# A change to a kernel

A Trainium2 kernel in raw Bass. Each change is traced through the code before it is run; then its result is given, and at the end why.

## The inputs

From the reference program:

~~~python
D_MODEL = 1024
BATCH = 1
SEQ = 256
DEPTH = 2
GRID_W = 64
CTX_LEN = 256
N_MIXERS = 2
EXPAND = 2
E_HY = EXPAND * D_MODEL
FILTER_EMB = 33
FILTER_WIDTH = 64
DECAY_TARGET = 1e-2
FAST_DECAY_PCT = 0.3
SLOW_DECAY_PCT = 1.5
MAX_DECAY = math.log(DECAY_TARGET) / FAST_DECAY_PCT
MIN_DECAY = math.log(DECAY_TARGET) / SLOW_DECAY_PCT
HEAD_DIM = 128
N_HEADS = (EXPAND * D_MODEL) // HEAD_DIM
N_KV = N_HEADS // 4
GROUP = N_HEADS // N_KV
QD = N_HEADS * HEAD_DIM
KVD = N_KV * HEAD_DIM
ROPE_AXIS_DIM = HEAD_DIM // 2
ROPE_THETA = 10000.0
Q_BLOCK = 128
EPS = 1e-6
W_LRU = D_MODEL // 2
LRU_BLOCKS = 8
LRU_C = 8.0
CONV_K = 4
SSM_HEAD_DIM = 64
SSM_D_INNER = D_MODEL
SSM_HEADS = SSM_D_INNER // SSM_HEAD_DIM
SSM_GROUPS = 2
SSM_STATE = 128
SSM_CHUNK = 128
SSM_CONV_CH = SSM_D_INNER + 2 * SSM_GROUPS * SSM_STATE
ATTN_HEAD_DIM = 64
ATTN_Q_HEADS = (D_MODEL // 2) // ATTN_HEAD_DIM
ATTN_KV_HEADS = 2
WINDOW = 128
ATTN_BLOCK = WINDOW
IN_COLS = sum(_SEG)
PEER_HEADS = 8
def setup_inputs(seed=0):
    out = dict(first_inputs(seed))
    for name, value in second_inputs(seed + 1).items():
        if name != "x":
            out[name + "_2"] = value
    return out
def setup_inputs(seed=0):
    import zlib
    import numpy as np
    out = dict(_drawn_inputs(seed))
    spreads = {}
    factors = {'hy_conv_b': 3.066,
     'hy_fb1': 6.618,
     'hy_fb2': 5.535,
     'hy_fb3': 4.985,
     'hy_freq': 4.307,
     'at_q_g': 7.492,
     'at_k_g': 8.0,
     'rg_conv_b_2': 3.534,
     'rg_ba_2': 64.0,
     'rg_bx_2': 47.316,
     'ssm_conv_b_2': 4.157,
     'ssm_d_2': 6.722,
     'ssm_norm_g_2': 5.216,
     'attn_sinks_2': 8.0}
    for name, (base, spread) in spreads.items():
        noise = np.random.default_rng([zlib.crc32(name.encode()), seed]).standard_normal(out[name].shape)
        drawn = base * np.exp(spread * noise) if base else spread * noise
        out[name] = __import__('jax').numpy.asarray(drawn.astype(out[name].dtype))
    for name, factor in factors.items():
        out[name] = (out[name] * factor).astype(out[name].dtype)
    return out
~~~

## The kernel

This version passes the check below. Parts that the changes do not touch are left out, as marked.

~~~python
from contextlib import ExitStack
import numpy as np
import concourse.bass as bass
from concourse import mybir
ALU = mybir.AluOpType
ACT = mybir.ActivationFunctionType
AX_X = mybir.AxisListType.X
F32 = mybir.dt.float32
F32R = mybir.dt.float32r
U32 = mybir.dt.uint32
P = 128
D = 1024
T = 256
T2 = 2 * T
KT = D // P
DEPTH = 2
CHUNK = 2048
UNITS = 4
UNIT = CHUNK // UNITS
RING = 4
E_HY = 2 * D
ADA_EARLY, ADA_LATE = 8, 16
CT = E_HY // P
HEADS, KV_HEADS = 16, 4
LRU_T, XBC_T, Z_T, Q_T = 4, 12, 8, 4
SSM_HEADS, SSM_GROUPS = 16, 2
PEER_HEADS, NKEYS, TOPK = 8, 128, 16
ROWS = 2 * PEER_HEADS
TOP = 16
BLOCKS = NKEYS
EARLY, MID = 32, 8
KEPT = MID + EARLY
MAIN = BLOCKS - KEPT
ALPHA = (2 * DEPTH) ** 0.25
SPLIT_FROM = 11
# ... lines 36 to 42 stand in the diff
LAYER = [("rg_w", 16), ("rg_b", 4), ("ba", 4), ("bx", 4), ("lam", 4), ("ssm_w", 48), ("ssm_b", 12),
         ("dt_bias", 1), ("a_log", 1), ("ssm_d", 8), ("ssm_g", 8), ("ln1_g", 8), ("ln1_b", 8), ("ln2_g", 8),
         ("ln2_b", 8), ("sinks", 8)]
WIDE = [("w_dt", 128), ("keys", 256), ("rg_wax", 1024), ("amask", 2 * T)]
def columns(table):
    at, out = 0, {}
    for name, n in table:
        out[name] = (at, n)
        at += n
    return out, at
class Uses:
    def __init__(self, n):
        self.n, self.base = n, 0
    def at(self, off, i=0, per=0):
        k = self.base + off
        return k % self.n, (k // self.n + i * (per // self.n) if per else k // self.n)
def program(nc, A, out):
    ctx = ExitStack()
    with ctx:
        def sb(name, shape, dt=F32):
            return ctx.enter_context(nc.sbuf_tensor(name, shape, dt))
        def sem(name):
            return ctx.enter_context(nc.semaphore(name))
        def sems(name, n):
            return [sem(f"{name}{i}") for i in range(n)]
# ... lines 68 to 79 left out
        ident, ones, iota = C["ident"], C["ones"], C["iota"]
# ... lines 81 to 95 left out
            def take(self, *shape):
                n = int(np.prod(shape))
                ap = self.mem[:, self.at:self.at + n]
                self.at += n
                assert self.at <= ARENA, self.at
                if len(shape) == 2:
                    ap = ap.rearrange("p (a b) -> p a b", a=shape[0])
                if len(shape) == 3:
                    ap = ap.rearrange("p (a b c) -> p a b c", a=shape[0], b=shape[1])
                if len(shape) == 4:
                    ap = ap.rearrange("p (a b c d) -> p a b c d", a=shape[0], b=shape[1], c=shape[2])
                return ap
        def view(ap, a):
            return ap.rearrange("p (a b) -> p a b", a=a)
        bank = [ctx.enter_context(nc.psum_tensor(f"bank{b}", [P, 512], F32)) for b in range(8)]
        H1_R = view(arena_r("h1_r", 0, 2 * KT * T2)[:, :], 2 * KT)
        H1_HI, H1_LO = H1_R[:, 0:KT, :], H1_R[:, KT:, :]
        c1 = Carve(2 * KT * T2)
        YG_AT = c1.at
        YG = c1.take(CT, T2)
        YG_HI = H1_R
        YG_LO = view(arena_r("yg_r", YG_AT, CT * T2)[:, :], CT)
        hyc_at, hyc_n = columns(HYC)
        hyc_t = c1.take(hyc_n)
        HC = {k: hyc_t[:, a:a + m] for k, (a, m) in hyc_at.items()}
# ... lines 121 to 127 stand in the diff
        PR4_AT = c1.at
        PR4 = c1.take(4, 512)
        CX = c1.take(3, 512)
        U = c1.take(512)
        FOLD = c1.take(2, 2, P)
        ZS1 = c1.take(512)
        YT = c1.take(2, 512)
        HSIN = c1.take(T)
        LATE = c1.take(KT, 256)
        end1 = c1.at
        ADAROW = arena[:, YG_AT:YG_AT + ADA_EARLY * 256].rearrange("p (n c) -> p n c", n=ADA_EARLY)
        HF = Carve(YG_AT + 2 * 3072).take(4, T)
        keep = BLOCKS * T + 2 * UNITS * UNIT
        KEEP1 = arena[:, keep:keep + P]
        SILC = arena[:, keep + P:keep + 3 * P].rearrange("p (k s) -> p k s", s=32)
        LROW = arena[:, keep + 3 * P:keep + 5 * P]
        assert keep + 5 * P <= ARENA - VEC
        adac = KEEP1[:, 0:96].rearrange("p (l n s) -> p l n s", l=2, n=24)
        adag = KEEP1[:, 96:128].rearrange("p (l k s) -> p l k s", l=2, k=8)
        SQ1 = arena[:, 0:KT * T2].rearrange("p (k t) -> p k t", k=KT)
        RS1 = KB
        TM1 = Carve(PR4_AT).take(KT, T2)
        SQT, SQACC = TM1[:, 0:2, :], TM1[:, 2, :]
        assert PR4_AT + KT * T2 <= BLOCKS * T
# ... lines 152 to 172 left out
        OG_LO, OG_HI = view(og_r[:, 0:HEADS * T], HEADS), view(og_r[:, HEADS * T:2 * HEADS * T], HEADS)
# ... lines 174 to 196 left out
        MH_HI = view(arena_r("mh_hi", BLOCKS * T + 2 * UNITS * UNIT, KT * T)[:, :], KT)
        MH_LO = view(arena_r("mh_lo", RG_AT, KT * T)[:, :], KT)
        end3 = c3.at
        MIX_LO = view(arena_r("mix_lo", MIX_AT, 16 * T)[:, :], 16)
        MIX_HI = view(arena_r("mix_hi", PRJ_AT, 16 * T)[:, :], 16)
        YS = SQ
        XN = view(Carve().take(2 * D), 2)
# ... lines 204 to 219 left out
        IDW = arena_r("ident_r", BLOCKS * T + 2 * UNITS * UNIT, 3 * P)
# ... lines 221 to 228 left out
        NEAR = view(wide_t[:, 0:2 * P], 2)
# ... lines 230 to 252 left out
        X = view(res[:, :], KT)
        h = view(res[:, 0:KT * T], KT)
        tmp = view(res[:, KT * T:], KT)
        h_hi = view(res_r[:, KT * T:], KT)
        YQ = tmp
        h_lo2 = view(res_r[:, 0:KT * T], KT)
# ... lines 259 to 275 left out
        ada_rows = sem("ada_rows")
# ... lines 277 to 282 left out
        z_in, hyc_in = sem("z_in"), sem("hyc_in")
# ... lines 284 to 291 left out
        def wide(ap, axis, n):
            shape = list(ap.shape)
            shape.insert(axis, n)
            return ap.unsqueeze(axis).to_broadcast(shape)
# ... lines 296 to 363 left out
        def lo_quarter(v, name, i, j, q, n, buf, last):
            v.wait_ge(split_hi, n + 1)
            v.tensor_tensor(SPLIT[:, buf, 1, :], raw_quarter(name, i, j, q), SPLIT[:, buf, 0, :].bitcast(F32),
                            ALU.subtract).then_inc(split_lo, 1)
            if last:
                v.drain().then_inc(chunk_done[slot_of(name, i, j)[0]], 1)
        def split_activations(v, src, hi, lo):
# ... lines 371 to 374 left out
            for k in range(2):
                v.tensor_tensor(lo[:, k * n:(k + 1) * n, :], src[:, k * n:(k + 1) * n, :],
                                hi[:, k * n:(k + 1) * n, :].bitcast(F32), ALU.subtract)
# ... lines 378 to 385 left out
        def parts_vector(v, src, hi, lo, base):
            for q in range(UNITS):
                v.wait_ge(part_hi, base + q + 1)
                v.tensor_tensor(piece(lo, q), piece(src, q), piece(hi, q).bitcast(F32), ALU.subtract).then_inc(part_lo, 1)
# ... lines 390 to 408 left out
        def ahead(e, n, work, drain, started=False):
# ... lines 410 to 447 left out
        def ada_cols_of(pe, ap, row):
            for n in range(2):
                mm = pe.matmul(ap[:, 2 * n:2 * n + 2], row[:, n * P:(n + 1) * P], C["sel"], start=True, stop=True)
# ... lines 451 to 463 left out
        def ada_bias(v, ap, src, at, n):
            return v.tensor_tensor(ap.rearrange("p (n s) -> p n s", s=2), src.rearrange("p (n s) -> p n s", s=2),
                                   wide(V1["ada_b"][:, at:at + n], 2, 2), ALU.add)
        def ada_scale(v, l, a, b):
            v.scalar_tensor_tensor(adag[:, l, a:b], adac[:, l, 8 + a:8 + b], 1.0,
                                   wide(V1["norm_g"][:, 8 * l + a:8 * l + b], 2, 2), ALU.add, ALU.mult)
# ... lines 470 to 520 left out
        def scaled(v, p):
            q = slice(2 * p, 2 * p + 2)
            v.tensor_tensor(TM1[:, q, :], X[:, q, :], wide(RS1, 1, 2), ALU.mult)
# ... lines 524 to 530 left out
        def rms_lo(v, l, p):
            q = slice(2 * p, 2 * p + 2)
            v.wait_ge(part_hi, rms_parts(l) + p + 1)
            v.tensor_tensor(H1_LO[:, q, :], TM1[:, q, :], H1_HI[:, q, :].bitcast(F32), ALU.subtract).then_inc(part_lo, 1)
# ... lines 535 to 554 left out
        def sums_tensor(pe, half):
            for k in range(4 * half, 4 * half + 4):
                pe.wait_ge(sq_ready, k + 1)
                mm = pe.matmul(bank[3][:, :], ones, SQ1[:, k, :], start=(k == 0), stop=(k == KT - 1))
            if half:
                mm.then_inc(ss_ready, 1)
        def sums1_tensor(pe):
            pe.wait_ge(acc_ready, KT - 2)
            pe.matmul(bank[3][:, :], ones, SQACC, start=True, stop=False)
            pe.wait_ge(sq_ready, 2 * KT)
            pe.matmul(bank[3][:, :], ones, SQT[:, 1, :], start=False, stop=True).then_inc(ss_ready, 1)
# ... lines 566 to 579 left out
        def filter_tensor(pe, q):
# ... lines 581 to 584 left out
            rhs = HC["z"][0:33, :] if q == 0 else HF[0:64, 2, :]
            if q:
                pe.wait_ge(f_sin, q)
            pe.matmul(bank[4][0:64, 0:T], V1["fw"][0:rows, 64 * q:64 * q + 64], rhs,
                      start=True, stop=True).then_inc(f_mm, 1)
        def filter_vector(v, q):
            a, n = HF[0:64, 0, :], HF[0:64, 1, :]
            v.wait_ge(f_mm, q + 1)
            v.tensor_scalar(a, bank[4][0:64, 0:T], V1["fb"][0:64, q:q + 1], V1["freq"][0:64, :], ALU.add, ALU.mult)
            v.drain()
            v.tensor_scalar(n, a, 1.0 / TWO_PI, MAGIC, ALU.mult, ALU.add)
            v.drain()
            v.tensor_scalar(n, n, MAGIC, None, ALU.subtract)
            v.drain()
            v.scalar_tensor_tensor(a, n, -PI_A, a, ALU.mult, ALU.add)
            v.drain()
            v.scalar_tensor_tensor(a, n, -PI_B, a, ALU.mult, ALU.add)
            v.drain()
            v.tensor_scalar(a, a, PI_MAX, -PI_MAX, ALU.min, ALU.max).then_inc(f_arg, 1)
        def filter_scalar(act):
            for q in range(3):
                act.wait_ge(f_arg, q + 1)
                act.activation(HSIN[0:64, :] if q == 2 else HF[0:64, 2, :], HF[0:64, 0, :], ACT.Sin).then_inc(f_sin, 1)
        kf_done = sem("kf_done")
# ... lines 609 to 614 stand in the diff
        t_done = sem("t_done")
        ut_ready = sem("ut_ready")
        udft_done = sem("udft_done")
        uspec_free = sem("uspec_free")
        y_ready = sem("y_ready")
        inv_done = sem("inv_done")
        zs_ready = sem("zs_ready")
        yg_done = sem("yg_done")
        def hyena_tiles(e, head, tail, back, first=None):
            (first or head)(0, 0)
            with e.Fori(0, CT // 2 - 1) as i:
                for j in range(2):
                    tail(i, j)
                    head(i + (j + 1) // 2, (j + 1) % 2)
                    back(i, j)
            i = CT // 2 - 1
            tail(i, 0)
            head(i, 1)
            back(i, 0)
            tail(i, 1)
            back(i, 1)
        def hyena_sync(sp, w_src, dec_src, w4_src):
            with sp.Fori(0, CT // 2) as i:
                for j in range(2):
# ... lines 639 to 648 left out
                    k = (q % 2) * (UNIT // P) + m
                    if parts is not None and k % 2 == 0:
                        pe.wait_ge(part_lo, parts + k // 2 + 1)
                    w = slice(m * P, (m + 1) * P)
                    mm = mm3(pe, bank[t][:, 0:width], SPLIT[:, q, 0, w], SPLIT[:, q, 1, w], H1_HI[:, k, 0:width],
                             H1_LO[:, k, 0:width], k == 0, k == KT - 1)
                mm.then_inc(unit_used, 1)
        def wait_tile(e, name, i, j, t):
            e.wait_ge(unit_used, unit_of(name, i, UNITS * j + 2 * t + 1) + 1 + UNITS)
        def hyena_tensor(pe):
            def head(i, j, parts=None):
                c = 2 * i + j
                pe.wait_ge(kb_ready, c + 2)
                pe.wait_ge(dec_landed[j], 32 * (i + 1))
                pe.wait_ge(late_used, c + 1)
                for tt in range(2):
                    mm = pe.matmul(bank[2][:, tt * 256:(tt + 1) * 256], HSIN[0:64, tt * P:(tt + 1) * P],
                                   DEC[0:64, j, 512:], start=True, stop=True)
                mm.then_inc(kf_done, 1)
                tile_product3(pe, "hy_in", i, 2 * j, 0, T2, parts)
                tile_product3(pe, "hy_in", i, 2 * j, 1, T2)
            def tail(i, j):
                c = 2 * i + j
                pe.wait_ge(hyc_in, 16)
# ... lines 673 to 693 stand in the diff
                tile_product3(pe, "hy_in", i, 2 * j + 1, 0, T2)
                pe.wait_ge(ada_rows, ADA_EARLY + c + 1)
                ada_cols_of(pe, bank[2][:, 256:260], LROW).then_inc(ada_cols, 1)
                pe.wait_ge(u_ready, c + 1)
                pe.wait_ge(yg_done, c + 1)
                for g in range(4):
                    mm = pe.transpose(bank[5][:, g * P:(g + 1) * P], FOLD[:, g // 2, g % 2, :], ident)
                mm.then_inc(t_done, 1)
                tile_product3(pe, "hy_in", i, 2 * j + 1, 1, T2)
                pe.wait_ge(ut_ready, c + 1)
                pe.wait_ge(uspec_free, c + 1)
                for part, (m, b) in enumerate((("fre", 6), ("fim", 7))):
                    for f in range(2):
                        mm = pe.matmul(bank[b][:, f * 256:(f + 1) * 256], HC[m][:, f * P:(f + 1) * P],
                                       UT[:, part * 256:(part + 1) * 256], start=True, stop=True)
                mm.then_inc(udft_done, 1)
            def back(i, j):
                c = 2 * i + j
                pe.wait_ge(y_ready, c + 1)
                for part, m in enumerate(("ire", "iim")):
                    for s in range(2):
                        for f in range(2):
                            mm = pe.matmul(bank[5][:, (2 * part + s) * P:(2 * part + s + 1) * P],
                                           PR4[:, 2 * part, f * 256 + s * P:f * 256 + (s + 1) * P],
                                           HC[m][:, f * P:(f + 1) * P], start=(f == 0), stop=(f == 1))
                mm.then_inc(inv_done, 1)
            hyena_tiles(pe, head, tail, back, first=lambda i, j: head(i, j, rms_parts(0)))
        def hyena_scalar(act):
            act.sem_inc(kspec_ready, 1)
            def hi(i, j, part):
                for q in (2 * part, 2 * part + 1):
                    hi_quarter(act, "hy_in", i, j, q, unit_of("hy_in", i, UNITS * j + q), q)
            hi(0, 0, 1)
            with act.Fori(0, CT // 2) as i:
# ... lines 728 to 734 stand in the diff
                    act.activation(KSPEC[:, 0:3, :], view(bank[3][:, 0:3 * P], 3), ACT.Copy)
                    act.activation(KSPEC[:, 3:5, :], view(bank[4][:, 0:2 * P], 2), ACT.Copy)
                    act.activation(KNORM[:, 0:1], bank[4][:, 2 * P:2 * P + 1], ACT.Copy).then_inc(kspec_ready, 1)
                    hi(i, 2 * j + 1, 1)
                    act.wait_ge(late_done, c + 2)
                    act.activation(LROW, bank[2][:, 0:256], ACT.Copy).then_inc(ada_rows, 1)
                    act.wait_ge(t_done, c + 1)
                    act.activation(UT, bank[5][:, :], ACT.Copy).then_inc(ut_ready, 1)
                    hi(i, 2 * j + 2, 0)
                    wait_tile(act, "hy_in", i, 2 * j + 1, 1)
                    act.wait_ge(yg_done, c + 1)
                    act.activation(ZS1, bank[1][:, :], ACT.Silu).then_inc(bank_free[1], 1)
                    act.drain().then_inc(zs_ready, 1)
                    hi(i, 2 * j + 2, 1)
        def two(ap):
            return ap.rearrange("p (s t) -> p s t", s=2)
        def hyena_vector(v):
            v.sem_inc(uspec_free, 1)
            v.sem_inc(yg_done, 1)
            v.sem_inc(late_used, 1)
            conv_w = V1["conv_w"].rearrange("p (c q k) -> p c q k", c=CT, q=3)
            conv_b = V1["conv_b"].rearrange("p (c q) -> p c q", c=CT)
            def conv(c, q, src):
                o, s = two(CX[:, q, :]), two(src)
                v.tensor_scalar(o, s, conv_w[:, c, q, 1:2], conv_b[:, c, q:q + 1], ALU.mult, ALU.add)
                v.drain()
                v.scalar_tensor_tensor(o[:, :, 1:T], s[:, :, 0:T - 1], conv_w[:, c, q, 0:1], o[:, :, 1:T],
                                       ALU.mult, ALU.add)
                v.drain()
                return v.scalar_tensor_tensor(o[:, :, 0:T - 1], s[:, :, 1:T], conv_w[:, c, q, 2:3], o[:, :, 0:T - 1],
                                              ALU.mult, ALU.add)
            def lo(i, j, part):
                for q in (2 * part, 2 * part + 1):
                    lo_quarter(v, "hy_in", i, j, q, unit_of("hy_in", i, UNITS * j + q), q, q == UNITS - 1)
            lo(0, 0, 1)
            def head(i, j):
                c = 2 * i + j
                v.wait_ge(kf_done, c + 1)
                v.wait_ge(dec_landed[j], 32 * (i + 1))
                v.tensor_tensor(KB, bank[2][:, :], DEC[:, j, 0:512], ALU.mult).then_inc(kb_ready, 1)
# ... lines 775 to 785 stand in the diff
                v.tensor_tensor(U, CX[:, 0, :], CX[:, 1, :], ALU.mult)
                v.drain()
                u = two(U)
                v.tensor_tensor(FOLD[:, 0], u[:, :, 0:P], u[:, :, T - 1:P - 1:-1], ALU.add)
                v.tensor_tensor(FOLD[:, 1], u[:, :, 0:P], u[:, :, T - 1:P - 1:-1], ALU.subtract).then_inc(u_ready, 1)
            def tail(i, j):
                c = 2 * i + j
                lo(i, 2 * j + 1, 1)
                wait_tile(v, "hy_in", i, 2 * j + 1, 0)
                conv(c, 2, bank[0][:, :]).then_inc(bank_free[0], 1)
                lo(i, 2 * j + 2, 0)
                v.wait_ge(ada_cols, ADA_EARLY + c + 1)
                late = KEEP1[:, 4 * ADA_EARLY:96].rearrange("p (c n) -> p c n", c=ADA_LATE)
                bias = V1["ada_b"][:, 2 * ADA_EARLY:48].rearrange("p (c n) -> p c n", c=ADA_LATE)
                v.tensor_tensor(late[:, c, :].rearrange("p (n s) -> p n s", s=2),
                                bank[2][:, 256:260].rearrange("p (n s) -> p n s", s=2), wide(bias[:, c, :], 2, 2),
                                ALU.add).then_inc(late_used, 1)
                v.wait_ge(kspec_ready, c + 2)
                v.reciprocal(KNORM[:, 1:2], KNORM[:, 0:1])
                v.drain()
                v.tensor_scalar(KNORM[:, 2:3], KNORM[:, 1:2], -1.0, None, ALU.mult)
                v.tensor_scalar(YT[:, 0, :], U, col(V1["hy_d"], c), None, ALU.mult)
                lo(i, 2 * j + 2, 1)
                v.wait_ge(udft_done, c + 1)
# ... lines 810 to 820 stand in the diff
            def back(i, j):
                c = 2 * i + j
                v.wait_ge(inv_done, c + 1)
                halves = bank[5][:, :].rearrange("p (a s t) -> p a s t", a=2, s=2)
                y = two(YT[:, 1, :])
                y0 = two(YT[:, 0, :])
                lo_half, hi_half = slice(0, P), slice(T - 1, P - 1, -1)
                v.scalar_tensor_tensor(y[:, :, lo_half], halves[:, 1], KNORM[:, 1:2], y0[:, :, lo_half], ALU.mult, ALU.add)
                v.scalar_tensor_tensor(y[:, :, hi_half], halves[:, 1], KNORM[:, 2:3], y0[:, :, hi_half], ALU.mult, ALU.add)
                v.drain()
                v.scalar_tensor_tensor(y[:, :, lo_half], halves[:, 0], KNORM[:, 1:2], y[:, :, lo_half], ALU.mult, ALU.add)
                v.scalar_tensor_tensor(y[:, :, hi_half], halves[:, 0], KNORM[:, 1:2], y[:, :, hi_half], ALU.mult, ALU.add)
                v.drain()
                v.tensor_tensor(YT[:, 1, :], YT[:, 1, :], CX[:, 2, :], ALU.mult)
                v.drain()
                v.wait_ge(zs_ready, c + 1)
                v.tensor_tensor(YG[:, c, :], YT[:, 1, :], ZS1, ALU.mult).then_inc(yg_done, 1)
            hyena_tiles(v, head, tail, back)
            v.drain()
            ada_scale(v, 1, 0, KT)
            v.drain()
        def add_gated(v, name, l, seqs):
            def add(i, j):
                n = i * RING + j
                b, _ = bank_of(name, i, j)
# ... lines 846 to 895 left out
        def prep_tensor(pe):
            for g in range(KV_HEADS):
                pe.wait_ge(head_sq, g + 1)
                pe.matmul(bank[2 + g][:, :], ones, PRB[:, g, :], start=True, stop=True).then_inc(head_ss, 1)
# ... lines 900 to 917 left out
        def prep_vector(v):
# ... lines 919 to 932 left out
            for g in range(KV_HEADS):
                v.drain()
                v.wait_ge(head_turned, g + 1)
                v.tensor_tensor(RT1[:, 0:T], KR[:, g, 0:T], RO["cos"], ALU.mult)
                v.tensor_tensor(RT2[:, 0:T], bank[2 + g][:, 0:T], RO["sin"], ALU.mult)
# ... lines 938 to 949 left out
        def heads_tensor(pe):
            pe.wait_ge(q_in, 1)
            def squares(n):
                pe.wait_ge(head_sq, KV_HEADS + n + 1)
                pe.matmul(bank[0][:, :], ones, SQA, start=True, stop=True).then_inc(head_ss, 1)
# ... lines 955 to 1021 left out
        def heads_vector(v):
# ... lines 1023 to 1025 left out
            def normed(n):
# ... lines 1027 to 1031 left out
                v.tensor_tensor(two(RT1), two(QN), wide(RO["cos"], 1, 2), ALU.mult)
            def rotated(n):
                v.wait_ge(head_turned, KV_HEADS + n + 1)
                v.tensor_tensor(two(RT2), two(bank[0][:, :]), wide(RO["sin"], 1, 2), ALU.mult)
# ... lines 1036 to 1041 left out
            def pair(g, pp, more):
                n = 2 * g + pp
                for q in range(4):
                    v.wait_ge(s_done, 4 * n + q + 1)
                    v.reduce_max(STAT[:, 0, q:q + 1], bank[4 + q][:, :], AX_X)
# ... lines 1047 to 1178 left out
        def norm1_vector(v, l):
# ... lines 1180 to 1188 left out
            for k2 in range(4):
                v.wait_ge(part_hi, (5 + 2 * l) * UNITS + k2 + 1)
                v.tensor_tensor(two_tiles(h_lo2, k2), two_tiles(HX, k2), two_tiles(h_hi, k2).bitcast(F32),
                                ALU.subtract).then_inc(part_lo, 1)
# ... lines 1193 to 1262 left out
        def rows_vector(v, l):
            for k2 in range(4):
                v.wait_ge(mh_hi, 4 * l + k2 + 1)
                v.tensor_tensor(two_tiles(MH_LO, k2), two_tiles(h, k2), two_tiles(MH_HI, k2).bitcast(F32),
                                ALU.subtract).then_inc(mh_lo, 1)
# ... lines 1268 to 1382 left out
        def front_tensor(pe, l, tile):
# ... lines 1384 to 1392 left out
            pe.matmul(bank[5][:, :], ones[0:16, :], ADP[0:16, tile, :], start=True, stop=True).then_inc(bcast_done, 1)
# ... lines 1394 to 1413 left out
        def squares_tensor(pe, l, g):
# ... lines 1415 to 1417 left out
            for t in range(4):
                mm = pe.matmul(bank[6][:, 256:512], ones, YQ[:, 4 * g + t, :], start=(t == 0), stop=(t == 3))
# ... lines 1420 to 1430 left out
        def out_tensor(pe, l, j):
            name = f"out{l}"
            pe.wait_ge(part_lo, (4 + 2 * l) * UNITS + j // 2 + 1)
            for q in range(UNITS):
                k, half = OUT_K[2 * j + q // 2], q % 2
                pe.wait_ge(split_lo, unit_of(name, 0, UNITS * j + q) + 1)
                for tt in range(2):
                    s = slice(tt * P, (tt + 1) * P)
                    mm = mm3(pe, mix_acc(tt, half)[:, :], MIX_HI[:, k, s], MIX_LO[:, k, s], SPLIT[:, q, 0, :],
                             SPLIT[:, q, 1, :], False, True, skip_group_check=True)
# ... lines 1441 to 1521 left out
        def values_scalar(act, l):
            act.wait_ge(vtk_mm, l + 1)
            act.activation(VTK, view(bank[2][:, 0:2 * P], 2), ACT.Copy).then_inc(vtk_ready, 1)
# ... lines 1525 to 1634 left out
        def softplus_rows(v, l):
# ... lines 1636 to 1646 left out
            for c in range(2):
                s = slice(c * P, (c + 1) * P)
                v.tensor_tensor_scan(cum[:, s], ones[0:16, :], da[:, s], 0.0, ALU.mult, ALU.add)
            v.drain().then_inc(dec_in, 1)
            v.tensor_tensor(AD[0:16], wide(cum, 1, SSM_HEADS), wide(ident[0:16, 0:16], 2, T), ALU.mult)
# ... lines 1652 to 1677 left out
        def columns_vector(v, l):
            v.wait_ge(colt_done, l + 1)
            v.tensor_copy(COLS, view(bank[3][:, 0:80], 5))
            v.drain().then_inc(cols_ready, 1)
        def maxima_vector(v, l, m0):
            sinks = LV[l]["sinks"].rearrange("p (m h) -> p m h", h=2)
            sm, st = SM[m0 % 2], ST[m0 % 2]
            for hh in range(2):
# ... lines 1686 to 1689 left out
                v.reduce_max(st[:, 0, c], view(sm[:, hh, :], 2), AX_X)
# ... lines 1691 to 1694 left out
        def normed_vector(v, l, m0):
            m, sm, st = 4 * l + m0, SM[m0 % 2], ST[m0 % 2]
            for hh in range(2):
# ... lines 1698 to 1703 left out
                v.tensor_tensor(view(sm[:, hh, :], 2), view(sm[:, hh, :], 2), wide(st[:, 4, c], 2, T),
# ... lines 1705 to 1718 left out
        def cb_vector(v, l, g):
            v.drain()
            v.wait_ge(cb_done, 2 * l + g + 1)
            v.tensor_tensor(CBM, view(bank[2][:, 0:2 * P], 2), wide(C["causal"], 1, 2), ALU.mult)
            v.tensor_copy(BT, bank[2][:, 2 * P:3 * P]).then_inc(cb_ready, 1)
        cols4 = COLS.rearrange("p a (n h) -> p a n h", h=2)
        def decayed_vector(v, l, tile):
# ... lines 1726 to 1728 left out
            v.tensor_tensor(seg, seg, wide(CBM, 1, 2), ALU.mult)
            v.tensor_tensor(EX1[:, par], EX1[:, par], wide(PRJ[:, C0 + tile // 4, P:2 * P], 1, 2),
                            ALU.mult).then_inc(m_ready, 1)
        def inputs_vector(v, l, tile):
            m, par = 8 * l + tile, tile % 2
            v.wait_ge(xt_done, m + 1)
            v.tensor_tensor(XDT[:, :, par, :].rearrange("p c (h d) -> p c h d", h=2),
                            bank[4][:, 0:2 * P].rearrange("p (c h d) -> p c h d", c=2, h=2),
                            wide(cols4[:, 0:2, tile, :], 3, 64), ALU.mult)
# ... lines 1738 to 1740 left out
            v.tensor_tensor(view(XDS, 2), view(XDT[:, 0, par, :], 2), wide(cols4[:, 4, tile, :], 2, 64),
                            ALU.mult).then_inc(xdt_ready, 1)
            v.wait_ge(bcast_done, m + 1)
            for hh in range(2):
                for c in range(2):
                    v.tensor_scalar(SEG[:, par, 2 * hh + c, :], bank[5][:, (2 * hh + c) * P:(2 * hh + c + 1) * P],
                                    cols4[:, 2 + c, tile, hh:hh + 1], 0.0, ALU.subtract, ALU.min)
# ... lines 1748 to 1764 left out
        def mix_vector(v, l, n):
            q = OUT_K[4 * n] // 4
            v.wait_ge(part_hi, (4 + 2 * l) * UNITS + n + 1)
            v.tensor_tensor(piece(MIX_LO, q), piece(MIX, q), piece(MIX_HI, q).bitcast(F32), ALU.subtract).then_inc(part_lo, 1)
        def mixer_vector(v, l):
# ... lines 1770 to 1828 left out
            v.tensor_tensor(MIX[:, 0:4, :], view(RG[:, 4, :], 4), PRJ[:, GATE0:GATE0 + 4, :], ALU.mult)
# ... lines 1830 to 1861 left out
        def peer_units(e, name, unit, begin=None, middle=None):
            def step(i, j, more):
# ... lines 1864 to 1866 left out
                if middle:
                    middle(i, j)
# ... lines 1869 to 1882 left out
        def peer_tensor(pe, l):
# ... lines 1884 to 1935 left out
            for tt in range(2):
                for k in range(KT):
                    turn = IDW[:, P:3 * P] if k % 2 == 0 else IDW[:, 0:2 * P]
                    acc = peer_acc(tt, k // 4)[:, (k % 4) // 2 * T:((k % 4) // 2 + 1) * T]
                    pe.matmul(acc, h_hi[:, k, tt * P:(tt + 1) * P], turn, start=(k % 4 == 0), stop=False)
                    pe.matmul(acc, h_lo2[:, k, tt * P:(tt + 1) * P], turn, start=False, stop=(k % 4 == 3))
            def rows_product(half, buf, par):
                v_hi, v_lo = SPLIT[:, buf, 0, :], SPLIT[:, buf, 1, :]
                for tt in range(2):
                    s = slice(tt * P, (tt + 1) * P)
                    mm = mm3(pe, peer_acc(tt, half)[:, :], GPR[:, par, 0, s], GPR[:, par, 1, s], v_hi, v_lo,
                             False, True, skip_group_check=True)
# ... lines 1948 to 1972 left out
        def peer_scalar(act, l):
# ... lines 1974 to 1980 left out
            for f in range(8):
                act.wait_ge(sc_done, 8 * l + f + 1)
                act.activation(SC[:, 4 * f:4 * f + 4, :], view(bank[2 + f % 4][:, :], 4), ACT.Copy).then_inc(sc_in, 1)
# ... lines 1984 to 1998 left out
            for tt in range(2):
                act.wait_ge(ijt_done, 2 * l + tt + 1)
                a = act.activation(PAIR[:, :, tt * P:(tt + 1) * P], view(bank[2 + tt][:, 0:3 * P], 3), ACT.Copy)
            a.then_inc(pair_ready, 1)
            act.drain()
            def hots_scalar(n):
                act.wait_ge(g_done, GROUPS * l + n + 1)
                t = 4 * (n % 2) + 1
                act.activation(NEAR[:, n % 2, :], iota, ACT.Abs, scale=-1.0, bias=pair[:, 2, n // 2, t, :])
                act.drain()
                act.activation(OHB[:, t, :], NEAR[:, n % 2, :], ACT.Relu, scale=-1.0, bias=ones[:, 0:1]).then_inc(hot_c, 1)
# ... lines 2010 to 2015 left out
            for n in range(GROUPS):
# ... lines 2017 to 2019 left out
                act.activation(G4[:, n, :, 0:MAIN + MID], view(bank[4 + n % 4][:, :], 4)[:, :, 0:MAIN + MID],
# ... lines 2021 to 2024 left out
            if l + 1 < DEPTH:
                act.drain()
                act.dma_start(wide_t[:], A["wide"][l + 1]).then_inc(wide_in, 16)
# ... lines 2028 to 2032 left out
            peer_units(act, name, lambda *a: hi_quarter(act, name, *a),
                       begin=lambda: act.wait_ge(unit_used, unit_of(name, 0, 2) + UNITS), middle=gelu)
# ... lines 2035 to 2060 left out
        def peer_vector(v, l):
# ... lines 2062 to 2075 left out
            with v.Fori(0, NR // TOP) as i:
                for a in range(TOP):
                    v.tensor_tensor(view(WK[:, a, 0, :], TOPK), wide(tv4[:, i, a, 0, :], 2, TOPK),
                                    wide(tv4[:, i, a, 1, :], 1, TOPK), ALU.add)
# ... lines 2080 to 2084 left out
            g0 = view(IJG[:, 0, :], NR)
            v.tensor_tensor(g0, BV, wide(BV[:, :, 0], 2, TOPK), ALU.subtract).then_inc(gate_in, 1)
# ... lines 2087 to 2094 left out
            for m in range(2):
                v.drain()
                v.tensor_tensor(eq, wide(PAF[:, m, :], 2, TOPK), wide(iota[:, 0:TOPK], 1, NR * TOPK), ALU.is_equal)
                v.drain()
                v.tensor_tensor(EQ2.rearrange("p n (k a) -> p n k a", a=TOPK), EQ.rearrange("p n (k a) -> p n k a", a=TOPK),
                                wide(tif[:, :, m, :], 2, TOPK), ALU.mult)
                v.drain()
                v.reduce_sum(IJG[:, 1 + m, :], eq2, AX_X)
            v.wait_ge(gate_exp, l + 1)
            v.reduce_sum(MXS[:, 0, :], g0, AX_X)
# ... lines 2105 to 2107 left out
            v.scalar_tensor_tensor(g0, g0, 1.0 / ALPHA, wide(MXS[:, 1, :], 2, TOPK), ALU.mult, ALU.mult)
# ... lines 2109 to 2114 left out
            def gated(b, x):
                v.wait_ge(g_in, GROUPS * l + x + 5)
                v.tensor_tensor(G4[:, x, :, MAIN + MID:], view(bank[4 + b][:, :], 4)[:, :, MAIN + MID:], G4[:, x, :, MAIN + MID:], ALU.mult)
# ... lines 2118 to 2139 left out
            def gate(i, j):
# ... lines 2141 to 2148 left out
                v.tensor_tensor(g_lo, GA, g_hi.bitcast(F32), ALU.subtract).then_inc(gp_ready, 1)
            peer_units(v, name, lambda i, j, q, n, buf: lo_quarter(v, name, i, j, q, n, buf, q == 3), middle=gate)
            name = f"post{l}"
            def kept(i, j, par, mid):
# ... lines 2153 to 2159 left out
                v.tensor_tensor(g_lo, g, g_hi.bitcast(F32), ALU.subtract).then_inc(gp_ready, 1)
# ... lines 2161 to 2172 left out
        def _(sp):
            sp.dma_start(vec_t, A["vec"]).then_inc(vec_in, 16)
            sp.dma_start(HC["z"], A["hyc"][:, hyc_n - T:hyc_n]).then_inc(z_in, 16)
# ... lines 2176 to 2185 left out
            sp.dma_start(wide_t[:], A["wide"][0]).then_inc(wide_in, 16)
# ... lines 2187 to 2204 left out
        def _(pool):
            pool.wait_ge(ada_rows, ADA_EARLY)
            pool.dma_start(hyc_t[:, 0:hyc_n - T], A["hyc"][:, 0:hyc_n - T]).then_inc(hyc_in, 16)
# ... lines 2208 to 2216 left out
        def _(act):
# ... lines 2218 to 2222 left out
            act.wait_ge(yg_done, CT + 1)
# ... lines 2224 to 2320 left out
            pe.sem_inc(rg_act, 4)
            pe.sem_inc(g_done, 2)
            pe.sem_inc(g_in, 4)
            for l in range(DEPTH):
                mixer_tensor(pe, l)
                tokens_tensor(pe, 2 * l + 1, f"out{l}")
                peer_tensor(pe, l)
                norm2_tensor(pe, l)
def tiles(w, order, kt):
    k, n = w.shape
    t = w.reshape(kt, P, n // P, P).transpose(2, 1, 0, 3)[list(order)].reshape(len(order), P, kt * P)
    per = CHUNK // (kt * P)
    return np.ascontiguousarray(t.reshape(-1, per, P, kt * P).transpose(0, 2, 1, 3).reshape(-1, P, CHUNK))
def cols(v):
    return np.asarray(v).reshape(-1, P).T
def rows_to(a, rows=P):
    a = np.asarray(a)
    return np.concatenate([a, np.zeros((rows - a.shape[0],) + a.shape[1:], a.dtype)], 0) if a.shape[0] < rows else a
def constants():
    f = np.float32
    s = np.arange(P)
    q, k = np.arange(P)[:, None], np.arange(T)[None, :]
    block0 = (k <= q)
    block1 = np.where(k < P, k > q, k - P <= q)
    amask = np.where(np.stack([block0, block1], 1), 0.0, -1e30).astype(f)
# ... lines 2346 to 2359 stand in the diff
    iim[0] /= 2
    split = lambda m: m.reshape(2, P, -1).transpose(1, 0, 2).reshape(P, -1)
    lin = np.linspace(0.0, 1.0, T, dtype=f)[:, None]
# ... lines 2363 to 2376 stand in the diff
    rot = np.zeros((P, P))
    for base in (0, 64):
        for c in range(32):
            rot[base + c + 32, base + c] = -1
            rot[base + c, base + c + 32] = 1
    rope = np.concatenate([np.cos(angle.astype(f)).T, np.sin(angle.astype(f)).T, rot], 1).astype(f)
    return const, amask.reshape(P, -1), hyc, np.ascontiguousarray(d.astype(f)), rope
def layout(a):
    f = np.float32
    one = lambda v: rows_to(np.asarray(v).reshape(-1, 1))
    const, amask, hyc, decay, rope = constants()
    x = np.concatenate([a["x"][0].T.reshape(KT, P, T), a["ctx"][0].T.reshape(KT, P, T)], 2).transpose(1, 0, 2)
    inner = CT
    conv_w = a["hy_conv_w"][0].reshape(3, 3, CT, P)[:, [1, 2, 0]]
    conv_b = a["hy_conv_b"][0].reshape(3, CT, P)[[1, 2, 0]]
    vec = np.concatenate([
        np.stack([cols(a["c"][0]), cols(a["c_ctx"])], 2).reshape(P, 16),
        np.concatenate([cols(a["norm_g"][l]) for l in range(2)], 1),
        np.concatenate([cols(a["ada_b"][l]) for l in range(2)], 1),
        conv_w.transpose(3, 2, 1, 0).reshape(P, 144), conv_b.transpose(2, 1, 0).reshape(P, 48),
        cols(a["hy_d"][0]), one(a["at_q_g"][0]), one(a["at_k_g"][0]),
        one(a["hy_fb1"][0]), one(a["hy_fb2"][0]), one(a["hy_fb3"][0]), one(a["hy_freq"][0]),
        cols(a["emb_ln_g_2"]), cols(a["emb_ln_b_2"]),
        rows_to(a["hy_fw1"][0]), rows_to(a["hy_fw2"][0]), rows_to(a["hy_fw3"][0])], 1)
    lay, wide = [], []
    for l in range(DEPTH):
        wax = np.zeros((2, LRU_T, P, P), f)
# ... lines 2404 to 2407 left out
        keys = np.zeros((P, 256), f)
        keys[0:64, 0:P] = a["peer_keys_2"][l, 0].T
        keys[64:P, P:] = a["peer_keys_2"][l, 1].T
        lay.append(np.concatenate([
            a["rg_conv_w_2"][l].reshape(4, LRU_T, P).transpose(2, 1, 0).reshape(P, 16), cols(a["rg_conv_b_2"][l]),
            cols(a["rg_ba_2"][l]), cols(a["rg_bx_2"][l]), cols(a["rg_lambda_2"][l]),
            a["ssm_conv_w_2"][l].reshape(4, XBC_T, P).transpose(2, 1, 0).reshape(P, 48), cols(a["ssm_conv_b_2"][l]),
# ... lines 2415 to 2417 left out
        wide.append(np.concatenate([
            a["w_in_2"][l][:, 3584:3600].reshape(KT, P, 16).transpose(1, 0, 2).reshape(P, 128), keys,
            wax.transpose(2, 0, 1, 3).reshape(P, 1024), amask], 1))
    hy = [t for c in range(CT) for t in (CT + c, 2 * CT + c, c, 3 * CT + c)]
    w4 = a["hy_fw4"][0].reshape(64, 2, CT, P).transpose(2, 0, 1, 3).reshape(CT, 64, 256)
    at = a["at_w_in"][0]
    arrays = {
        "const": const, "vec": vec, "lay": np.stack(lay), "wide": np.stack(wide), "hyc": hyc, "decay": decay, "rope": rope, "w4": w4, "xin": x,
        "w_ada": a["ada_w"].reshape(2, KT, P, 12, 256).transpose(0, 3, 2, 1, 4).reshape(24, P, CHUNK),
# ... lines 2427 to 2431 left out
    for l in range(DEPTH):
        w = a["w_in_2"][l]
        heads = [hd for m in range(4) for hd in (m, m + 4)]
        wq = w[:, 3600:4112].reshape(D, 8, 64)[:, heads].reshape(D, 512)
        wcat = np.concatenate([w[:, 0:512], w[:, 2048:3584], wq, w[:, 4112:4368], w[:, 512:2048]], 1)
# ... lines 2437 to 2439 left out
        wo = np.concatenate([wo[0:512], wo[1536:].reshape(8, 64, D)[heads].reshape(512, D), wo[512:1536]], 0)
        arrays[f"w_out{l}"] = wo.reshape(16, P, D)[OUT_K].reshape(8, 2, P, D).transpose(0, 2, 1, 3).reshape(8, P, CHUNK)
        arrays[f"w_wq{l}"] = tiles(a["peer_wq_2"][l], range(8), KT)
        u = a["peer_u_2"][l].reshape(P, BLOCKS, KT, P).transpose(1, 3, 2, 0).reshape(BLOCKS, P, D)
        v = a["peer_v_2"][l].reshape(P, BLOCKS, D).transpose(1, 0, 2)
        arrays[f"w_peer{l}"] = np.concatenate([u, v], 2)
    return {k: np.ascontiguousarray(v) for k, v in arrays.items()}
def kernel(**inputs):
# ... lines 2448 to 2455 left out
    return r.results[0]["out_h"].transpose(2, 1, 0).reshape(1, T, D)
~~~

## The check

Each version is built for the chip and then run in the instruction-level simulator with its race detector on. The run must end, and the outputs must be finite and agree with the reference within bounds. A version can fail by a data race, a semaphore race, a deadlock, NaN or inf, wrong values, a read of memory that it has not written, or a refusal by the build. The simulator fills memory that was never written with NaN and refuses most reads of bytes that still belong to an earlier tile. The race detector takes semaphore waits and drains, with what follows from them, as order. Queue order serves between TensorE's matmuls and transposes, except in the row-tile case below; on another engine it does not order a compute instruction's write after an earlier compute instruction's read, whatever the distance. It also counts as data races, when nothing orders them, two engines on one PSUM bank and 32-partition quadrant, reads included; two matmuls from different row tiles of one tiling mode into one bank and quadrant; and two Pool instructions in which different Q7 cores both read or both write the same 16 partitions, the cores being counted from each operand's start partition. A wait on an engine's compute instruction covers its earlier compute instructions. Most reads of SBUF or PSUM bytes last written under another tensor's name are refused, padding included.

## Change 1, to the kernel above

~~~diff
--- before.py
+++ after.py
@@ -36,7 +36,7 @@
 OUT_K = [*range(4, 12), *range(0, 4), *range(12, 16)]
 LOG1P_TERMS = [1.0 / n for n in (15, 13, 11, 9, 7, 5, 3)]
 CONST = [("ident", P), ("ones", P), ("iota", P), ("causal", P), ("eps6", 1), ("eps5", 1), ("epsh", 1), ("sel", 2)]
-HYC = [("re", 2 * T), ("sn", 2 * T), ("rex", 2 * P), ("fre", T), ("fim", T), ("ire", T), ("iim", T), ("z", T)]
+HYC = [("ce", P), ("rex", P), ("co", P), ("se", P), ("so", P), ("row", P), ("m", 2), ("fre", T), ("fim", T), ("ire", T), ("iim", T), ("z", T)]
 ROPE = [("cos", T), ("sin", T), ("rot", P)]
 VEC1 = [("c", 16), ("norm_g", 16), ("ada_b", 48), ("conv_w", 144), ("conv_b", 48), ("hy_d", 16), ("q_g", 1),
         ("k_g", 1), ("fb", 3), ("freq", 1), ("emb_g", 8), ("emb_b", 8), ("fw", 192)]
@@ -121,7 +121,9 @@
         DEC = c1.take(2, 768)
         KB = c1.take(512)
         KSD = c1.take(2, 256)
+        KF = c1.take(4, P)
         KABS = c1.take(512)
+        KSUM = c1.take(P)
         UT = c1.take(512)
         KSPEC = c1.take(5, P)
         KNORM = c1.take(3)
@@ -609,6 +611,7 @@
         kb_ready = sem("kb_ready")
         ksd_ready = sem("ksd_ready")
         kabs_ready = sem("kabs_ready")
+        kabs_in = sem("kabs_in")
         kdft_done = sem("kdft_done")
         kspec_ready = sem("kspec_ready")
         u_ready = sem("u_ready")
@@ -673,21 +676,14 @@
                 pe.wait_ge(ksd_ready, c + 1)
                 pe.wait_ge(kabs_ready, c + 1)
                 pe.wait_ge(kspec_ready, c + 1)
-                for f in range(2):
-                    for tt in range(2):
-                        pe.matmul(bank[3][:, f * P:(f + 1) * P], HC["re"][:, tt * T + f * P:tt * T + (f + 1) * P],
-                                  KSD[:, 0, tt * P:(tt + 1) * P], start=(tt == 0), stop=(tt == 1))
-                for tt in range(2):
-                    pe.matmul(bank[3][:, 2 * P:3 * P], HC["rex"][:, tt * P:(tt + 1) * P],
-                              KSD[:, 0, tt * P:(tt + 1) * P], start=(tt == 0), stop=(tt == 1))
-                for f in range(2):
-                    for tt in range(2):
-                        pe.matmul(bank[4][:, f * P:(f + 1) * P], HC["sn"][:, tt * T + f * P:tt * T + (f + 1) * P],
-                                  KSD[:, 1, tt * P:(tt + 1) * P], start=(tt == 0), stop=(tt == 1))
-                for g in range(4):
-                    mm = pe.matmul(bank[4][:, 2 * P:2 * P + 1], KABS[:, g * P:(g + 1) * P], ones[:, 0:1],
-                                   start=(g == 0), stop=(g == 3))
-                mm.then_inc(kdft_done, 1)
+                middle = wide(KSD[0:1, 0, P:2 * P], 1, 2)
+                pe.matmul(view(bank[3][:, 0:2 * P], 2), HC["row"][0:1, :], middle, start=True, stop=False, skip_group_check=True)
+                pe.matmul(bank[3][:, 0:P], HC["ce"], KF[:, 0, :], start=False, stop=True, skip_group_check=True)
+                pe.matmul(bank[3][:, P:2 * P], HC["rex"], KF[:, 0, :], start=False, stop=True, skip_group_check=True)
+                pe.matmul(bank[3][:, 2 * P:3 * P], HC["co"], KF[:, 1, :], start=True, stop=True)
+                pe.matmul(bank[4][:, 0:P], HC["se"], KF[:, 2, :], start=True, stop=True)
+                pe.matmul(bank[4][:, P:2 * P], HC["so"], KF[:, 3, :], start=True, stop=True)
+                pe.matmul(bank[4][:, 2 * P:2 * P + 1], KSUM, ones[:, 0:1], start=True, stop=True).then_inc(kdft_done, 1)
                 pe.wait_ge(kb_ready, c + 3)
                 pe.wait_ge(late_landed, 16 * (c + 1))
                 ada_rows_of(pe, bank[2], lambda k: LATE[:, k, :]).then_inc(late_done, 1)
@@ -728,7 +724,7 @@
                 for j in range(2):
                     c = 2 * i + j
                     act.wait_ge(kb_ready, c + 3)
-                    act.activation(KABS, KB, ACT.Abs).then_inc(kabs_ready, 1)
+                    act.activation(KABS, KB, ACT.Abs).then_inc(kabs_in, 1)
                     hi(i, 2 * j + 1, 0)
                     act.wait_ge(kdft_done, c + 1)
                     act.wait_ge(uspec_free, c + 1)
@@ -775,11 +771,19 @@
                 v.drain()
                 kb = KB.rearrange("p (a f c) -> p a f c", a=2, f=2)
                 v.tensor_tensor(view(KSD[:, 0, :], 2), kb[:, :, 0, :], kb[:, :, 1, :], ALU.add)
-                v.tensor_tensor(view(KSD[:, 1, :], 2), kb[:, :, 0, :], kb[:, :, 1, :],
-                                ALU.subtract).then_inc(ksd_ready, 1)
+                v.tensor_tensor(view(KSD[:, 1, :], 2), kb[:, :, 0, :], kb[:, :, 1, :], ALU.subtract)
+                v.drain()
+                v.wait_ge(hyc_in, 16)
+                s0, s1, d0, d1 = KSD[:, 0, 0:P], KSD[:, 0, P:], KSD[:, 1, 0:P], KSD[:, 1, P:]
+                v.tensor_tensor(KF[:, 0, :], s0, s1, ALU.add)
+                v.scalar_tensor_tensor(KF[:, 1, :], s1, HC["m"][:, 1:2], s0, ALU.mult, ALU.add)
+                v.tensor_tensor(KF[:, 2, :], d0, d1, ALU.subtract)
+                v.scalar_tensor_tensor(KF[:, 3, :], d0, HC["m"][:, 0:1], d1, ALU.mult, ALU.add).then_inc(ksd_ready, 1)
                 wait_tile(v, "hy_in", i, 2 * j, 0)
                 conv(c, 0, bank[0][:, :]).then_inc(bank_free[0], 1)
                 lo(i, 2 * j + 1, 0)
+                v.wait_ge(kabs_in, c + 1)
+                v.reduce_sum(KSUM, KABS.rearrange("p (g c) -> p c g", g=4), AX_X).then_inc(kabs_ready, 1)
                 wait_tile(v, "hy_in", i, 2 * j, 1)
                 conv(c, 1, bank[1][:, :]).then_inc(bank_free[1], 1)
                 v.drain()
@@ -810,11 +814,11 @@
                 ur = bank[6][:, :].rearrange("p (f s c) -> p f s c", f=2, s=2)
                 ui = bank[7][:, :].rearrange("p (f s c) -> p f s c", f=2, s=2)
                 pr = [PR4[:, n, :].rearrange("p (f s c) -> p f s c", f=2, s=2) for n in range(4)]
-                v.tensor_tensor(pr[0], ur, wide(KSPEC[:, 0:2, :], 2, 2), ALU.mult)
+                v.tensor_tensor(pr[0], ur, wide(KSPEC[:, 0:3:2, :], 2, 2), ALU.mult)
                 v.tensor_tensor(pr[1], ui, wide(KSPEC[:, 3:5, :], 2, 2), ALU.mult)
                 v.tensor_tensor(pr[2], ur, wide(KSPEC[:, 3:5, :], 2, 2), ALU.mult)
-                v.tensor_tensor(pr[3][:, 0], ui[:, 0], wide(KSPEC[:, 2, :], 1, 2), ALU.mult)
-                v.tensor_tensor(pr[3][:, 1], ui[:, 1], wide(KSPEC[:, 1, :], 1, 2), ALU.mult).then_inc(uspec_free, 1)
+                v.tensor_tensor(pr[3][:, 0], ui[:, 0], wide(KSPEC[:, 1, :], 1, 2), ALU.mult)
+                v.tensor_tensor(pr[3][:, 1], ui[:, 1], wide(KSPEC[:, 2, :], 1, 2), ALU.mult).then_inc(uspec_free, 1)
                 v.drain()
                 v.tensor_tensor(PR4[:, 0, :], PR4[:, 0, :], PR4[:, 1, :], ALU.subtract)
                 v.tensor_tensor(PR4[:, 2, :], PR4[:, 2, :], PR4[:, 3, :], ALU.add).then_inc(y_ready, 1)
@@ -2346,14 +2350,21 @@
     const = np.concatenate([np.eye(P), np.ones((P, P)), np.tile(s, (P, 1)), (s[:, None] <= s[None, :]),
                             np.full((P, 1), 1e-6), np.full((P, 1), 1e-5), np.full((P, 1), 1e-5 / ALPHA ** 2),
                             (s[:, None] % 32 == np.arange(2)[None, :])], 1).astype(f)
-    t, fr = np.arange(T)[:, None], np.arange(T)[None, :]
+    turn = np.concatenate([np.arange(P), [P], np.arange(T - 1, P, -1)])
+    order = np.concatenate([np.arange(0, T, 2), np.arange(1, T, 2)])
+    t, fr = np.arange(P)[:, None], order[None, :]
     ang = 2 * np.pi * ((t * fr) % T2) / T2
-    alt = (-1.0) ** np.arange(T)
+    alt = (-1.0) ** np.arange(P)
     re, sn = np.cos(ang), -np.sin(ang)
+    ce, co, se, so = re[:, 0:P], re[:, P:], sn[:, 0:P], sn[:, P:].copy()
+    so[0] = -alt
+    row = np.zeros((P, P))
+    row[0] = alt - 1
+    ones = (np.arange(P)[:, None] > 0) * np.array([[1.0, -1.0]])
     at = 2 * np.pi * ((2 * np.arange(P)[:, None] + 1 - T) * fr % (2 * T2)) / (2 * T2)
     fre, fim = np.cos(at), -np.sin(at)
     fim[:, 0] = -np.sin(np.pi * (np.arange(P) - (T - 1) / 2))
-    rex = re[:, 0:P].copy()
+    rex = ce.copy()
     rex[:, 0] = alt
     ire, iim = fre.T * (2.0 / T2), fim.T * (2.0 / T2)
     ire[0] /= 2
@@ -2363,14 +2374,14 @@
     wv = (f(2 * np.pi) * np.arange(T, dtype=f)[:, None] / f(T)).astype(f)
     bands = np.linspace(1e-4, 15, 16, dtype=f)[None, :]
     arg = (bands * wv).astype(f)
-    z = np.concatenate([lin, np.cos(arg), -np.sin(arg)], 1).astype(f).T
-    hyc = np.concatenate([split(re), split(sn), split(rex), fre, fim, split(ire), split(iim), rows_to(z)], 1).astype(f)
+    z = np.concatenate([lin, np.cos(arg), -np.sin(arg)], 1).astype(f).T[:, turn]
+    hyc = np.concatenate([ce, rex, co, se, so, row, ones, fre, fim, split(ire), split(iim), rows_to(z)], 1).astype(f)
     lo, hi = np.log(1e-2) / 1.5, np.log(1e-2) / 0.3
     deltas = np.abs(np.linspace(lo, hi, E_HY, dtype=f))
     dec = np.exp(-lin * deltas[None, :]).astype(f)
     back = dec.copy()
     back[0] = 0
-    d = np.stack([dec, back], 1).reshape(2, P, 2, CT, P).transpose(3, 1, 0, 2, 4).reshape(CT, P, 512)
+    d = np.stack([dec[turn], back[turn]], 1).reshape(2, P, 2, CT, P).transpose(3, 1, 0, 2, 4).reshape(CT, P, 512)
     inv = (1.0 / (10000.0 ** (np.arange(0, 64, 2, dtype=f) / f(64)))).astype(f)
     row, col = (np.arange(T) // 64).astype(f), (np.arange(T) % 64).astype(f)
     angle = np.concatenate([row[:, None] * inv, row[:, None] * inv, col[:, None] * inv, col[:, None] * inv], 1)
~~~

### Trace

1. The hunks in order.
- `HYC`: six [P, 128] tables, a 2-column `m`, four [P, 256] tables and `z`.
- Carve: new `KF` (4×128) and `KSUM` (128) in the arena.
- Semaphore: new `kabs_in`.
- TensorE tail: banks 3 and 4 are filled by seven matmuls, one of them K=1.
- ScalarE: Abs increments `kabs_in` instead of `kabs_ready`.
- VectorE head: four folds into `KF`, a `hyc_in` wait, a `reduce_sum` into `KSUM`.
- VectorE tail: new `KSPEC` indices.
- Host: time order `turn`, frequency order `order`, new tables, `z` and `d` permuted.

2. Space. The old `hyc_n` is 512+512+256+4·256+256 = 2560. The new one is 6·128+2+4·256+256 = 2050. `KF` and `KSUM` add 640, so everything behind them moves by 130 columns.
   - The start of `PR4`: 8192 (H1) + 8192 (YG) + 2050 + 1536 + 512 + 512 + 512 + 512 + 128 + 512 + 640 + 3 = 23301.
   - `assert PR4_AT + KT * T2 <= BLOCKS * T`: 23301+4096 = 27397 against 32768, so it holds.
   - `end1`: 23301+2048+1536+512+512+512+1024+256+2048 = 31749 columns, 126996 bytes, against 131072 bytes where the region after `BLOCKS * T` begins.
   - `KEEP1` starts at 36864, clear of this. The use of `end1` itself is left out.

3. Do the DMA slices still match? The host concatenates ce, rex, co, se, so, row, ones, fre, fim, ire, iim, z, the order of `HYC`, with the same 2050 columns. `z` is the last T columns for the SP load, and the Pool load takes `0:hyc_n - T`. So `m` and `row` land under `hyc_in`. TensorE waits `hyc_in` in the tail; VectorE now waits 16 before reading `HC["m"]`. Every new table is covered.

4. Time order. `turn` is 0..127, 128, 255..129, so after the split into two halves s0[p]=k[p], s1[p]=k[256-p] for p>0, and s1[0]=k[128]. `z[:, turn]`, `dec[turn]` and `back[turn]` are permuted alike, and `HSIN` inherits it. `back[0]=0` is set before the permutation and index 0 stays at position 0. The absolute sum does not depend on the order.

5. Even cosine. For f=2m, cos(2π(256−t)f/512) equals cos(2πtf/512), so `KF[0]` = s0+s1 serves p>0. At p=0 the sum is k[0]+k[128] with weight 1, while k[128] needs (−1)^m. `row[0] = alt - 1` multiplied by `KSD[0:1, 0, P:2P]`, which is k[128], supplies the difference. For `rex`, column 0 is (−1)^t, k[128] needs +1, and `row[0,0]` is 0. Both halves are right.

6. Odd and sine parts.
   - Odd cosine flips sign under 256−t; `m[:,1]` is −1, and 0 at p=0, where k[128] needs cos(πf/2)=0.
   - Even sine is antisymmetric: d0−d1, with row 0 of `se` zero.
   - Odd sine is symmetric: d1 + m0·d0, which at p=0 leaves d1[0]=k[128]. It needs −sin(π(2m+1)/2) = −(−1)^m, and `so[0] = -alt` gives that.

7. Do the spectra pair correctly? Bank 3 holds ce, rex, co and so `KSPEC` 0, 1, 2; bank 4 gives 3, 4. `KSPEC[:, 0:3:2, :]` selects 0 and 2, two rows, the two frequency tiles of `ur`. `pr[3][:,0]` takes rex at 1 and `pr[3][:,1]` takes co at 2. `fre` and `fim` use the same `fr`, and `ire`, `iim` are their transposes. The first frequency is still 0, so `fim[:, 0]` and the halvings of row 0 still apply. `row` is reassigned as a position only after `hyc` is built. Values agree.

8. PSUM bits. The K=1 matmul with `start=True` clears bank 3 in all four quadrants, writes columns 0–255 and sets their bits. `ce` and `rex` with `start=False` then add, since the Trainium skill's PSUM page says a set bit means accumulate. `co` with `start=True` clears the bank's bits but not its data, and no later matmul adds to 0–255. In bank 4 three closed single-matmul groups follow one another. The output view is [P,2,128] = 256 columns within one bank; the moving operand is [1,2,128] with a zero step. Stationary and moving both start at partition 0.

9. Is the K=1 matmul a different row tile from the K=128 ones into bank 3? It occupies the first row strip, and the others use the full array, so they are not two row tiles of one tiling mode; the PSUM page names that case for the collision. The same page has PSUM writes landing in issue order. How the detector files this mixed pair is not printed; it remains the least certain point.

10. Is `KABS` overwritten while VectorE reads it? The reduction of tile c increments `kabs_ready`, TensorE waits `kabs_ready` c+1 before `kdft_done`, and ScalarE waits `kdft_done` c+1 before the Abs of tile c+1. Ordered.

11. Reuse of `KF`, `KSUM`, `KSD`. TensorE reads them, the K=1 operand in `KSD` included, up to `kdft_done`. VectorE's tail(c) waits `kspec_ready` c+2; ScalarE starts it at 1 and raises it after `kdft_done` c+1. head(c+1) comes after tail(c), so all overwrites follow the reads, and VectorE's own earlier fold reads are covered through `ksd_ready`. `v.drain()` stands between `KSD` and the folds. The fold increment on the last of four covers its earlier ones.

12. Deadlock over `kabs_in`. In head(0) VectorE raises `kb_ready` with the `KB` product, then later waits `kabs_in` 1. ScalarE does Abs first in its loop, needing `kb_ready` 3. For a middle tile c=7, tail(6) on VectorE ends with `lo(i, 2*j+2, 1)`, which needs the matching `hi`, the last item of ScalarE's iteration 6; ScalarE is thus free for Abs(7). Before the wait, VectorE also runs `lo(i, 2*j+1, 0)`, whose `hi` comes after Abs on ScalarE. For c=15 the order is the same. TensorE's head products, needed by `wait_tile`, precede its tail wait for `kabs_ready`. No cycle. The early `hyc_in` wait depends on `ada_rows` 8 and a Pool DMA; TensorE's `hyc_in` wait needed the same, and nothing in VectorE's head feeds the printed part of that chain.

13. Operands. The folds and the `[P,1]` scalar are float32 in SBUF, all from partition 0, so no quadrant mismatch. `reduce_sum` sees [P,128,4] and gives [P,128], the free axis only. `KSUM` as stationary with `ones[:, 0:1]` gives the column sum per channel, as `KNORM` expects.

14. Weighing. Values, space, semaphores and order all close. The riskiest new access is the K=1 matmul into bank 3 followed by `ce` and `rex`; it closes by issue order and by `start=False` onto set bits. The forecast is a pass, with doubt left for that mixed pair and unseen builder checks.

Verdict before the run: it passes the check (chance of passing: 79 in 100).

### Result

The version passed the check. It also gave the right result on a Trainium2 chip.

## Why change 1 passed

A near version failed with a data race:

~~~text
RaceCondition: Single-core race (core 0)
READ(arena_51) without proper synchronization with prior op WRITE(arena_51) that updates hyc_in to 16, but this READ only waited on hyc_in >= 0. The prior op is SDMA packets on SWDGE queue 0 (qPoolDynamic) engines 0,1,2,3,4,5,6,7,8,9,10,11,12,13,14,15 (#0 on engine 0).
Prior Instruction I-821 :  PL DMACopy wait:S[ada_rows]>=8 out=[dt.float32@arena_51_set+16384:[[40192, 128], [1, 1794]]] in=[dt.float32@in_hyc_set:[[2050, 128], [1, 1794]]] queue=qPoolDynamic mode=Copy oob_is_err=True cce_op=AluOpType.bypass single_packet=False ant_dge_precooked=False  update:S[hyc_in]+=16
[cut]
~~~

From that version to this one:

~~~diff
--- before.py
+++ after.py
@@ -774,4 +774,5 @@
                 v.tensor_tensor(view(KSD[:, 1, :], 2), kb[:, :, 0, :], kb[:, :, 1, :], ALU.subtract)
                 v.drain()
+                v.wait_ge(hyc_in, 16)
                 s0, s1, d0, d1 = KSD[:, 0, 0:P], KSD[:, 0, P:], KSD[:, 1, 0:P], KSD[:, 1, P:]
                 v.tensor_tensor(KF[:, 0, :], s0, s1, ALU.add)
~~~

The change gives VectorE its first printed reads of the `hyc` table: `HC["m"][:, 1:2]` and `HC["m"][:, 0:1]`, scalar operands of the `KF` folds. Those bytes are written by the Pool DMA of `hyc_t[:, 0:hyc_n - T]`, which adds 16 to `hyc_in`. TensorE's `pe.wait_ge(hyc_in, 16)` stands in its tail and orders only TensorE's later work and what follows from it. In the printed lines nothing that VectorE meets before the folds of the first tile follows from that DMA.

The line that keeps it right is `v.wait_ge(hyc_in, 16)`, after the drain and before the folds. The near version differs by this line alone. Its message names the DMACopy I-821 as the write, `hyc_in` reaching 16, and a READ that "only waited on hyc_in >= 0". The cut text does not show the reader's instruction; likely it is the fold with `HC["m"][:, 1:2]`, the first read of `m`. The write's row of 1794 elements equals 2050 − 256, so `m` at columns 768 and 769 lies inside it.

The rule is from the check's text and the message: a read is ordered after a DMA's write only by semaphore waits or drains and what follows from them. The Trainium skill's DMA page agrees that the full increment of 16 means the data has landed.

The trace in hindsight. The forecast was right. Step 3 decided it: it names the new VectorE read of `HC["m"]` and the wait that covers it; step 12 checks that this wait makes no cycle. Step 2's "everything behind them moves by 130 columns" holds only for what follows both `KF` and `KSUM`. The table shrinks by 2560 − 2050 = 510 and `KF` with `KSUM` add 640, but `KF` stands before `KABS`, so `DEC`, `KB` and `KSD` move by −510, `KABS` by +2, and only what follows `KSUM` by +130. The sums 23301, 27397 and 31749 recount correctly. Step 12 is false where it says that tail(6) on VectorE ends with `lo(i, 2*j+2, 1)`: the wait on `udft_done` and the `PR4` products come after it; the `hi` that this `lo` needs is still the last item of ScalarE's iteration 6. The result settles step 9's doubt about the K=1 matmul beside K=128 ones in bank 3, for the checker and the chip run. Step 14 names that matmul as riskiest; the near version broke at the `m` read.

To carry over. When a change gives an engine its first read of a table loaded by DMA, check that this engine itself waits for the full DMA increment, directly or through a chain, before that read; a wait on another engine's queue does not serve unless something carries it over.
